# A change to a kernel

A Trainium2 kernel in raw Bass. Each change is traced through the code before it is run; then its result is given, and at the end why.

## The inputs

From the reference program:

~~~python
D_MODEL = 1024
BATCH = 1
SEQ = 256
DEPTH = 2
GRID_W = 64
CTX_LEN = 256
N_EVEN = (DEPTH + 1) // 2
N_ODD = DEPTH // 2
EPS = 1e-6
ROPE_HEAD_DIM = 64
ROPE_FREQS = ROPE_HEAD_DIM // 4
ROPE_BASE = 10000.0
SC_WIDTH = D_MODEL // 2
DA_HEADS = 4
DA_HEAD_DIM = ROPE_HEAD_DIM
DA_V_DIM = 2 * DA_HEAD_DIM
DA_QK_WIDTH = DA_HEADS * 2 * DA_HEAD_DIM
DA_WIDTH = DA_HEADS * DA_V_DIM
Q_BLOCK = 128
EVEN_SPLITS = (SC_WIDTH, 2 * SC_WIDTH, 3 * SC_WIDTH, 3 * SC_WIDTH + DA_QK_WIDTH, 3 * SC_WIDTH + 2 * DA_QK_WIDTH)
EVEN_IN = 3 * SC_WIDTH + 2 * DA_QK_WIDTH + DA_WIDTH
EVEN_OUT = SC_WIDTH + DA_WIDTH
POOL_WINDOWS = (2, 4, 8, 16)
POOL_RADII = tuple(w // 2 for w in POOL_WINDOWS)
POOL_GROUPS = 4
POOL_WIDTH = D_MODEL // 2
POOL_GROUP_DIM = POOL_WIDTH // POOL_GROUPS
RET_HEADS = 4
RET_QK_DIM = ROPE_HEAD_DIM
RET_V_DIM = 2 * RET_QK_DIM
RET_QK_WIDTH = RET_HEADS * RET_QK_DIM
RET_WIDTH = RET_HEADS * RET_V_DIM
RET_CHUNK = 128
ODD_OUT = POOL_WIDTH + RET_WIDTH
TOP_K = 4
def setup_inputs(seed=0):
    out = dict(first_inputs(seed))
    for name, value in second_inputs(seed + 1).items():
        if name != "x":
            out[name + "_2"] = value
    return out
def setup_inputs(seed=0):
    import zlib
    import numpy as np
    out = dict(_drawn_inputs(seed))
    spreads = {}
    factors = {'da_q_norm': 5.52,
     'da_k_norm': 4.811,
     'da_lq1': 7.666,
     'da_lk1': 8.0,
     'da_lq2': 6.449,
     'da_lk2': 8.0,
     'da_subln_g': 2.728,
     'pool_scale': 3.641,
     'ret_gn_g': 6.269,
     'ffn_conv_b': 8.0,
     'g_post_mix_2': 2.937,
     'attn_norm_w_2': 2.945,
     'hgrn_lb_2': 3.703,
     'hgrn_norm_w_2': 6.402,
     'g_post_ffn_2': 4.393,
     'b_router_2': 4.231,
     'b_gu_2': 8.0,
     'b_down_2': 8.0}
    for name, (base, spread) in spreads.items():
        noise = np.random.default_rng([zlib.crc32(name.encode()), seed]).standard_normal(out[name].shape)
        drawn = base * np.exp(spread * noise) if base else spread * noise
        out[name] = __import__('jax').numpy.asarray(drawn.astype(out[name].dtype))
    for name, factor in factors.items():
        out[name] = (out[name] * factor).astype(out[name].dtype)
    return out
~~~

## The kernel

This version passes the check below. Parts that the changes do not touch are left out, as marked.

~~~python
from contextlib import ExitStack
import numpy as np
import concourse.bass as bass
from concourse import mybir
ALU = mybir.AluOpType
ACT = mybir.ActivationFunctionType
AX = mybir.AxisListType
F32 = mybir.dt.float32
I32 = mybir.dt.int32
P = 128
D = 1024
DC = D // P
S = 256
T2 = 512
FFN = 2816
FC = FFN // P
EPS = 1e-6
LAM0 = 0.2
NE = 32
# ... lines 20 to 25 stand in the diff
HC = 32
VEC = [("cin", 16), ("c2", 8), ("mod_b0", 48), ("n1_0", 8), ("n2_0", 8), ("scw", 12), ("qg", 1), ("kg", 1),
       ("lq1", 1), ("lk1", 1), ("lq2", 1), ("lk2", 1), ("subln", 1), ("hlb", 8),
       ("mod_b1", 48), ("mod_b2", 48), ("n1_1", 8), ("n2_1", 8),
       ("pscale", 4), ("decf", 4), ("decb", 4), ("gng", 1),
# ... lines 31 to 33 left out
TAB = [("ones", 256), ("eps", 1), ("ident", 128), ("bd64", 128), ("rot", 128), ("cos", 256), ("sin", 256),
       ("tri", 128), ("hmask", 128), ("rbase", 256), ("iota", 2 * CAP), ("bidx", MAXB + 1),
       ("hreset", 256), ("fold4", NE), ("fold", 64)]
LATE = [("lncnt", 512), ("invc", 1024)]
def offsets(spec):
    at, out = 0, {}
    for name, n in spec:
        out[name] = (at, n)
        at += n
    return out, at
VOFF, NV = offsets(VEC)
TOFF, NT = offsets(TAB)
VLATE, TLATE = VOFF["mod_b1"][0], TOFF["tri"][0]
def tables():
    t = {}
    p = np.arange(P)
    t["ident"] = np.eye(P)
    t["ones"] = np.ones((P, 2 * P))
# ... lines 52 to 74 left out
    t["iota"] = np.broadcast_to(np.arange(2 * CAP) % CAP, (P, 2 * CAP))
    t["bidx"] = np.broadcast_to(np.arange(MAXB + 1), (P, MAXB + 1))
# ... lines 77 to 81 left out
            for spec in (TAB, LATE)]
def program(nc, xin, vec, tab, late, brouter, mod_w, ev_w_in, ev_w_out, od_w_in, od_w_out, pool_w,
            ffn_w_up, ffn_w_down, w_ada, w_in2, w_out2, w_router, w_gu, w_down, out):
    with ExitStack() as ctx:
        def sb(name, shape, dt=F32):
# ... lines 87 to 96 stand in the diff
        modv = sb("modv", [P, 3, 48, 2])
        gsc = sb("gsc", [P, 6, DC, 2])
        cs = sb("cs", [P, DC, 32])
        sel = sb("sel", [P, 64])
        sm = sb("sm", [P, 128])
        brow = sb("brow", [1, NE])
        rows = sb("rows", [P, 2, 256])
        topi = sb("topi", [P, 8], mybir.dt.uint32)
        wr = sb("wr", [P, DC, NE])
        itab = rows.rearrange("p a b -> p (a b)")[:, 0:3 * (MAXB + 1)].bitcast(I32).rearrange("p (r b) -> p r b", r=3)
        bank = [ctx.enter_context(nc.psum_tensor(f"bank{i}", [P, 512], F32)) for i in range(8)]
        def V(name, a=0, b=None):
            at, n = VOFF[name]
            return vecs[:, at + a:at + (n if b is None else b)]
        def V1(name, i=0):
            return V(name, i, i + 1)
        def C(name, a=0, b=None):
            at, n = TOFF[name]
            return tabs[:, at + a:at + (n if b is None else b)]
        ident, ones, bd64, rotm = C("ident"), C("ones", 0, P), C("bd64"), C("rot")
        def late_row(i):
            return xT[:, i, S:T2]
# ... lines 119 to 131 left out
        w_full = [sem(f"w_full{i}") for i in range(RING)]
        w_used = sem("w_used")
        names = {}
        def G(name):
            if name not in names:
                names[name] = sem(name)
            return names[name]
# ... lines 139 to 142 left out
        places = []
        ring_now = [RING]
        ring_use = [[0, -1] for _ in range(RING)]
        def place():
            i = min(range(ring_now[0]), key=lambda i: ring_use[i][1])
            uses, last = ring_use[i]
            ring_use[i] = [uses + 1, len(places)]
            places.append((i, uses, last))
            return i, uses
        def full(eng, key):
            b, n = turn[key]
            eng.wait_ge(bank_full[b], n + 1)
            return bank[b]
# ... lines 156 to 158 left out
        def release(ins, key):
            ins.then_inc(bank_free[turn[key][0]], 1)
# ... lines 161 to 195 left out
        AM = [half(41), half(47)]
        ST = [[big[:, 21 + n // 4, P * (n % 4):P * (n % 4) + P] for n in range(8)],
# ... lines 198 to 200 left out
            q0 = 64 * (hs[0] % 2)
            return tiles[q0:q0 + 64, hs[0] // 2:hs[0] // 2 + len(hs), P * qt:P * qt + P]
        def a2_turned(c):
            return (0, 1, 2, 3) if c < 2 else (0, 1, 4, 5)
        def a2_stat(u):
# ... lines 206 to 215 stand in the diff
        GL = big[:, 6, :]
        LI = big[:, 7, :]
        SI = big[:, 8, :]
        AV = big[:, 9, :]
        AC = big[:, 10, :]
# ... lines 221 to 228 stand in the diff
        posn = big[:, 13, 0:64].rearrange("p (t e) -> p t e", t=2)
        gate = big[:, 13, 64:128].rearrange("p (t e) -> p t e", t=2)
        offt = big[:, 13, 128:128 + MAXB + 1]
        lg = big[:, 13, 192:256].rearrange("p (t e) -> p t e", t=2)
        lr = big[:, 13, 256:320].rearrange("p (t e) -> p t e", t=2)
        msk = big[:, 13, 320:384].rearrange("p (t e) -> p t e", t=2)
        cum = big[:, 13, 384:416]
# ... lines 236 to 244 stand in the diff
                for i in range(4)]
        WSUM = [wring[:, NARROW + 2 + i, :].rearrange("p (t k n) -> p t k n", t=4, k=4) for i in range(2)]
        PART = [[wring[:, NARROW + 4, 768 * i + S * x:768 * i + S * x + S] for x in range(3)] for i in range(2)]
        COUT = [tmp[:, 4:6, :], big[:, 22:24, :]]
        PRODUCTS = {}
        order = 0
        for i in range(NPAIR + 1):
            for name in (("first", "t4", "t2", "t1", "b21", "t3") if i == 0 else
                         ("first", "b22", "t2", "t1", "b21", "t3", "t4")):
# ... lines 254 to 257 left out
        def pair_banks(i, half):
            return [bank[4 * (i % 2) + x][:, 0:half] for x in range(4)]
        PAIR_SLOT = {}
        SUMMED = [(0, 5)] + [(1, part) for part in range(5)] + [(2, 1), (2, 2)]
        at_half = [wring[:, NARROW + i // 2, D * (i % 2):D * (i % 2) + D] for i in range(10)]
        MODW = at_half[0:3]
        LATEW, LATE_SUM = [wring[:, 9, 0:D], wring[:, 9, D:], wring[:, 10, 0:D]], [wring[:, 11, 0:D], wring[:, 11, D:]]
        ACC = [at_half[6:8], at_half[3:5], at_half[5:7], at_half[7:8], at_half[8:9], at_half[9:10],
# ... lines 266 to 272 left out
        MOE = {}
# ... lines 274 to 277 left out
        def _(pe):
            pending = [0]
            def mm(o, l, r, start, stop, inc=None):
                ins = pe.matmul(o, l, r, start=start, stop=stop, skip_group_check=True)
                if inc is not None:
                    ins.then_inc(inc, 1)
                elif pending[0]:
                    ins.then_inc(w_used, 1)
                    pending[0] -= 1
                return ins
            def claim(key, b=None):
                if b is None:
# ... lines 290 to 295 left out
                return bank[b], bank_full[b]
            def slot(src):
                stream.append(src)
                i, uses = place()
                pe.wait_ge(w_full[i], 16 * (uses + 1))
                return wring[:, i, :]
            def done():
                pending[0] += 1
            def stat(key, mat, srcs, waits):
                bk, fl = claim(key)
                for i, s in enumerate(srcs):
                    waits(i)
                    last = i == len(srcs) - 1
                    mm(bk[:, 0:s.shape[-1]], mat, s, i == 0, last, fl if last else None)
            def norm(n):
                T = NORM[n][2]
                stat(("stat", n), ones, [hT[:, c, 0:T] for c in range(DC)],
# ... lines 313 to 324 left out
            def modulation(m, part):
                w = (mod_w[0], mod_w[1], w_ada[0])[m].rearrange("(p t) n -> p t n", t=8)
                bk, fl = claim(("mr", m, part), 7)
                for s in range(4):
                    ws = slot((w[:, 2 * s:2 * s + 2, D * part:D * part + D], 2048)).rearrange("p (k n) -> p k n", k=2)
# ... lines 330 to 335 left out
            def reduce(m, part):
                i = SUMMED.index((m, part))
                ws = ACC[i]
# ... lines 339 to 354 left out
            def project(keys, src, n, T, wait=True, first=0, tok0=0):
                ws = slot(src).rearrange("p (k n) -> p k n", k=8)
# ... lines 357 to 364 left out
            def project_rows(tag, w, c0, n, tiles, cols=range(2)):
                for s in cols:
                    ws = slot(colsrc(w, c0 + 256 * s)).rearrange("p (k n) -> p k n", k=8)
# ... lines 368 to 374 left out
            def contract(tag, w, srcs, T, waits, behind=None, between=None):
                ng = (len(srcs) + 7) // 8
                for pair in range(4):
                    b2 = [claim((tag, 2 * pair + cc)) for cc in range(2)]
                    for g in range(ng):
                        k0, k1 = 8 * g, min(8 * g + 8, len(srcs))
                        ws = slot(colsrc(w, 256 * pair, 256, k0, k1)).rearrange("p (k n) -> p k n", n=256)
# ... lines 382 to 393 left out
            def ffn_seven(l, T):
                n, half = 1 + 2 * l, T // 2
                norm(n)
                own = {}
# ... lines 398 to 538 left out
            def fill(u, held):
                ws = held.rearrange("p (k n) -> p k n", k=8)
# ... lines 541 to 566 left out
            for h in range(4):
                stat(("os", h), ones, [hT[:, h, :]], lambda i: pe.wait_ge(G("o_squared"), h + 1))
# ... lines 569 to 617 left out
            ws = slot((pool_w[0].rearrange("g c d -> c g d"), 512))
# ... lines 619 to 658 left out
            def a_pv(pair):
# ... lines 660 to 663 left out
                for i in range(len(hs)):
                    for kt in range(qt + 1):
                        for u, (bk, fl) in zip(pair, bks):
                            h = A2[u][1][i]
                            q0 = 64 * (h % 2)
                            at = P * (i * (qt + 1) + kt)
# ... lines 670 to 678 left out
            def hgrn_in(h):
# ... lines 680 to 684 left out
                for g in range(4):
                    bk, fl = claim(("dl", h, g))
                    ns = [n for n in (g, g + 4) if n < 7]
                    for n in ns:
                        mm(bk[:, P * (n // 4):P * (n // 4) + P],
# ... lines 690 to 692 left out
            def hgrn_out(h):
# ... lines 694 to 696 left out
                for tt in range(2):
                    mm(bk[:, P * tt:P * tt + P], IR[tt][:, P * h:P * h + P], AM[h % 2][:, P * tt:P * tt + P],
                       tt == 0, False)
                for n in range(1, 8):
                    mm(bk[:, HC * n:HC * n + HC], ST[h % 2][n], QE[h][:, HC * n:HC * n + HC],
# ... lines 702 to 731 left out
            for h in range(4):
                stat(("or2", h), ones, [hT[:, 4 + h, 0:S]], lambda i: freed(pe, ("or", h)))
            contract("wo2", w_out2[0], CAT2, S, lambda k: pe.wait_ge(G("cat2"), k + 1))
            stat("post", ones, [hT[:, c, 0:S] for c in range(DC)], lambda c: freed(pe, ("wo2", c)))
# ... lines 736 to 738 left out
            for i in range(4):
                for q in range(4):
                    ins = mm(bk[NE * q:NE * q + NE, P * i:P * i + P], V("bgu")[:, 4 * q + i::16], ident, i == 0, i == 3)
            ins.then_inc(fl, 1)
            bk, fl = claim("bd")
            for i in range(2):
                for r in range(4):
                    ins = mm(bk[NE * r:NE * r + NE, P * i:P * i + P], V("bdn")[:, 2 * r + i::8], ident, i == 0, i == 1)
# ... lines 747 to 750 left out
            for k in range(DC):
                s = k % 4
                hwait(5, k)
                mm(bk[NE * s:NE * s + NE, 0:S], wr[:, k, :], hT[:, k, 0:S], k < 4, k >= 4, fl if k == DC - 1 else None)
            freed(pe, "lp")
            for tt in range(2):
                bk, fl = claim(("lg", tt))
                mm(bk[:, 0:NE], LP[:, P * tt:P * tt + P], C("fold4"), True, False)
                mm(bk[:, 0:NE], ones[0:1, :], brow[0:1, :], False, True, fl)
            def turn_h2(tt):
                for g in range(2):
                    bk, fl = claim(("h2", tt, g), 6 + g)
                    for i in range(4):
                        ins = pe.transpose(bk[:, P * i:P * i + P], hT[:, 4 * g + i, P * tt:P * tt + P], ident)
# ... lines 765 to 768 left out
            for tt in range(2):
                bk, fl = claim(("rank", tt))
                mm(bk[:, 0:NE], C("tri"), msk[:, tt, :], True, tt == 0, fl if tt == 0 else None)
                if tt:
                    mm(bk[:, 0:NE], ones, msk[:, 0, :], False, True, fl)
            bk, fl = claim("count")
            for tt in range(2):
                mm(bk[:, 0:NE], ones, msk[:, tt, :], tt == 0, tt == 1, fl if tt else None)
# ... lines 777 to 783 stand in the diff
                for r in range(4):
                    ins = mm(bk[NE * r:NE * r + NE, P * tt:P * tt + P], gate[:, tt, :], ident, tt == 0, tt == 1)
            ins.then_inc(fl, 1)
            base = len(stream)
# ... lines 788 to 796 stand in the diff
                if inc is not None:
                    ins.then_inc(inc, 1)
            def halves(bk, i):
                return bk[CAP * i:CAP * i + CAP, :]
            def kchunk(x, k):
                at = P * (k % 4) + CAP * (k // 4)
                return x[:, at:at + CAP]
            def gather(sels, inc):
                pe.wait_ge(G("m_sel"), sels)
# ... lines 806 to 812 stand in the diff
                    ins = pe.transpose(dst[:, P * c:P * c + P], src[:, P * c:P * c + P], ident)
                ins.then_inc(inc, 1)
            def turn_act(hf):
                for c in (2 * hf, 2 * hf + 1):
                    at = 256 * (c // 2) + c % 2
                    ins = pe.transpose(bank[6 + c // 2][:, P * c:P * c + P], AV[:, at:at + 255:2], ident)
                    if c % 2:
                        ins.then_inc(G("m_at"), 1)
            def token_ids(sels, inc):
                pe.wait_ge(G("m_sel"), sels)
                for tt in range(2):
                    xmm(bank[7][0:1, 0:CAP], IDS[:, tt:tt + 1], SEL[:, tt, :], tt == 0, tt == 1,
                        G("m_rows") if tt else inc)
            def bias():
# ... lines 827 to 835 stand in the diff
                            inc = G("m_glu") if q == 1 else G("m_lin")
                        elif t < 7 and q == 3:
                            inc = G("moe_used")
                        elif t == 0 and q == 0:
                            inc = first
                        xmm(halves(bank[4 + q // 2], q % 2), kchunk(XG, t), ws[:, T2 * q:T2 * q + T2], False, t == 7, inc)
            def down(e, n, ss=range(4)):
                for s in ss:
                    if s < 2:
                        pe.wait_ge(G("m_ac"), 2 * n + s - 1)
                    ws = wslot(GUC + s, e).rearrange("p (j n) -> p j n", j=2)
                    for j in range(2):
                        k = 2 * s + j
                        for i in range(2):
                            last = j == 1 and i == 1
                            xmm(halves(bank[6], i), kchunk(AC, k), ws[:, j, T2 * i:T2 * i + T2], k == 0, k == 7,
                                (G("m_y") if s == 3 else G("moe_used")) if last else None)
            def scatter(inc=None, halfway=None):
                for c4 in range(4):
                    if c4 == 2 and halfway:
                        halfway()
                    for i in range(2):
                        c = 4 * i + c4
                        xmm(bank[c // 2][:, S * (c % 2):S * (c % 2) + S],
                            YK[CAP * i:CAP * i + CAP, P * c4:P * c4 + P], SGT[CAP * i:CAP * i + CAP, :],
# ... lines 861 to 866 left out
            nblk = pe.value_load(itab[0:1, 2, MAXB:MAXB + 1], min_val=NE, max_val=MAXB - 1)
            pe.wait_ge(G("m_rows_out"), 1)
            flip(bank[7], XS, 4, G("m_x"))
# ... lines 870 to 872 left out
            gate_up(range(8), 0)
            gather(2, G("moe_used"))
# ... lines 875 to 877 left out
            for i in range(2):
                for r in range(4):
                    of = slice(NE * r, NE * r + NE)
                    xmm(accs[r][:, S * i:S * i + S], BD[of, P * i:P * i + P], GT[of, :], i == 0, True)
# ... lines 882 to 884 left out
            flip(bank[7], XS, 4, G("m_x"))
# ... lines 886 to 888 left out
            pe.wait_ge(G("m_oh"), 2)
            bias()
            down(0, 1, range(2))
            token_ids(3, None)
            down(0, 1, range(2, 4))
# ... lines 894 to 903 stand in the diff
                    pe.wait_ge(G("m_oh"), b + 2)
                    pe.wait_ge(G("m_lin_in"), b + 1)
                pe.wait_ge(G("m_yk"), b)
                scatter(None, banks_read)
                bias()
# ... lines 909 to 915 left out
            flip(bank[7], SGS.rearrange("p t s -> p (t s)"), 2, G("m_gt"))
# ... lines 917 to 920 left out
            for n, c in enumerate((0, 1, 2, 3, 6, 7, 4, 5)):
# ... lines 922 to 925 left out
                mm(bank[4][:, 0:S], ones, hT[:, c, 0:S], n == 0, n == DC - 1, G("fin_stat") if n == DC - 1 else None)
        @block.scalar
        def _(act):
            chain = [0]
            def link(ins):
                chain[0] += 1
                ins.then_inc(G("act_chain"), 1)
                act.wait_ge(G("act_chain"), chain[0])
            def A(o, i, f, **kw):
                return act.activation(o, i, f, **kw)
            def rstd(key, o, n, width):
                bk = full(act, key)
                r = A(o, bk[:, 0:width], ACT.Ln, scale=1.0 / n, bias=C("eps"))
# ... lines 939 to 943 left out
            def norm_root(n, ready):
# ... lines 945 to 947 left out
                for c in range(DC):
                    ready(c)
                    A(hT[:, c, 0:T], xT[:, c, 0:T], ACT.Square).then_inc(G("x_squared"), 1)
# ... lines 951 to 967 left out
            def ffn_seven(l, T):
                half = T // 2
                for i in range(NPAIR + 1):
                    if i < NPAIR:
                        act.wait_ge(G(f"st_prod{l}"), PRODUCTS[i, "first"])
                        if i >= 2:
                            act.wait_ge(G(f"st_c22{l}"), i - 1)
                        A(PART[i % 2][0][:, 0:half], pair_banks(i, half)[0], ACT.Copy).then_inc(G(f"st_p1{l}"), 1)
# ... lines 976 to 985 left out
                    if i < NPAIR:
# ... lines 987 to 992 left out
                        A(COUT[i % 2][:, 0, 0:half], pair_banks(i, half)[0], ACT.Copy).then_inc(G(f"st_c11{l}"), 1)
# ... lines 994 to 1090 left out
            act.dma_start(xT[:, 2:DC, S:T2], late.rearrange("p (k s) -> p k s", s=S)).then_inc(G("late_loaded"), 16)
            link(A(sm[:, 24:32], vecs[:, VOFF["decf"][0]:VOFF["decf"][0] + 8], ACT.Exp))
            link(A(sm[:, 24:32], sm[:, 24:32], ACT.Copy, scale=-1.0))
            def decay(h):
# ... lines 1095 to 1099 left out
                A(EXPB, DISTB, ACT.Exp, scale=sm[:, 28 + h:29 + h]).then_inc(G("decays"), 1)
# ... lines 1101 to 1133 left out
            A(sm[:, 32:36], sm[:, 32:36], ACT.Sigmoid).then_inc(G("lb"), 1)
# ... lines 1135 to 1164 left out
            def a_exp(u):
                qt, hs = A2[u]
                w = P * (qt + 1)
                st = a2_stat(u)
                act.wait_ge(G("a_max"), u + 1)
                for i in range(len(hs)):
                    ins = A(tmp[:, u % 4, w * i:w * i + w], tmp[:, u % 4, w * i:w * i + w], ACT.Exp,
                            bias=st[:, i:i + 1], accum_out=st[:, 4 + i:5 + i])
                ins.then_inc(G("a_exp"), 1)
            def a_copy(u):
# ... lines 1175 to 1177 left out
                release(A(tmp[:, 4 + u % 2, :], bk[:, :], ACT.Copy), ("apt", u))
            def a_take(u):
# ... lines 1180 to 1183 left out
                A(a2_heads(OA_ALL, u), o, ACT.Copy)
                release(A(a2_heads(hT[:, :, S:T2], u), o, ACT.Square), ("ao", u))
            def copy_kdt(h):
# ... lines 1187 to 1189 left out
                release(A(KDT[h % 2], bk[:, 0:S], ACT.Copy), ("kdt", h))
            def take_or(h):
                bk = full(act, ("or", h))
                A(OR[h], bk[:, 0:S], ACT.Copy)
# ... lines 1194 to 1229 left out
            for c in range(DC):
                bk = full(act, ("wo2", c))
                A(Y2[c], bk[:, 0:S], ACT.Copy, scale=pgain[:, c:c + 1])
# ... lines 1233 to 1236 left out
            release(A(BG, bk[:, :], ACT.Copy), "bg")
            bk = full(act, "bd")
            release(A(BD, bk[:, 0:S], ACT.Copy), "bd")
            norm(5, lambda c: act.wait_ge(G("x_mixed"), c + 1))
            bk = full(act, "lp")
            release(A(LP, bk[:, 0:S], ACT.Copy), "lp")
# ... lines 1243 to 1249 stand in the diff
                A(rt[:, 32 * tt:32 * tt + 32], lg[:, tt, :], ACT.Exp, bias=sm[:, 104 + tt:105 + tt]).then_inc(G("gate_exp"), 1)
            take_h2(1)
            bk = full(act, "gt")
            release(A(GT, bk[:, 0:S], ACT.Copy), "gt")
            def take_rows_x(n):
                act.wait_ge(G("m_rows"), n)
                A(XS, bank[7][:, :], ACT.Copy).then_inc(G("m_rows_out"), 1)
            def take_columns(n):
                act.wait_ge(G("m_xn"), n - 2)
                act.wait_ge(G("m_lin"), n - 1)
                A(XG, XN, ACT.Copy).then_inc(G("m_xg"), 1)
            def sig(n):
                act.wait_ge(G("m_glu_in"), n)
                A(SI, GL, ACT.Sigmoid, scale=1.702).then_inc(G("m_sig"), 1)
            def take_act(n):
# ... lines 1265 to 1270 stand in the diff
            act.wait_ge(G("tables"), 2)
            nblk = act.value_load(itab[0:1, 2, MAXB:MAXB + 1], min_val=NE, max_val=MAXB - 1)
# ... lines 1273 to 1284 stand in the diff
            for c in range(6):
                A(hT[:, c, 0:S], bank[c // 2][:, S * (c % 2):S * (c % 2) + S], ACT.Square).then_inc(G("fin_sq_act"), 1)
            act.wait_ge(G("fin_stat"), 1)
            link(A(tmp[:, 0, 0:S], bank[4][:, 0:S], ACT.Ln, scale=1.0 / D, bias=C("eps")))
            A(tmp[:, 0, 0:S], tmp[:, 0, 0:S], ACT.Exp, scale=-0.5).then_inc(G("fin_rstd"), 1)
        @block.vector
        def _(dve):
            chain = [0]
            v = dve
            def link(ins):
                chain[0] += 1
                ins.then_inc(G("dve_chain"), 1)
                dve.wait_ge(G("dve_chain"), chain[0])
            def TT(o, a, b, op):
                return v.tensor_tensor(o, a, b, op)
            def TS(o, a, s1, s2, op0, op1=None):
                return v.tensor_scalar(o, a, s1, s2, op0, op1) if op1 is not None else v.tensor_scalar(o, a, s1, None, op0)
# ... lines 1302 to 1319 left out
            def norm(n):
                T = NORM[n][2]
                dve.wait_ge(G("rstd"), n + 1)
                for c in range(DC):
                    TT(hT[:, c, 0:T], xT[:, c, 0:T], tmp[:, 0, 0:T], MUL).then_inc(G("x_scaled"), 1)
            def residual(tag, m, part, T):
                for c in range(DC):
                    bk = full(dve, (tag, c))
                    for hf in range(T // S):
                        ins = STT(xT[:, c, S * hf:S * hf + S], bk[:, S * hf:S * hf + S],
                                  modv[:, m, 8 * part + c, hf:hf + 1], xT[:, c, S * hf:S * hf + S], MUL, ADD)
# ... lines 1331 to 1333 left out
            def accumulate(m, part, ts=range(8)):
                i = SUMMED.index((m, part))
                for t in ts:
# ... lines 1337 to 1346 left out
            def residual_pair(tag, m, part, pair, T):
                for c in (2 * pair, 2 * pair + 1):
                    bk = full(dve, (tag, c))
                    for hf in range(T // S):
                        ins = STT(xT[:, c, S * hf:S * hf + S], bk[:, S * hf:S * hf + S],
                                  modv[:, m, 8 * part + c, hf:hf + 1], xT[:, c, S * hf:S * hf + S], MUL, ADD)
                    release(ins, (tag, c))
            def weight_sums(l, i):
                at, uses, last = places[PAIR_SLOT[l, i]]
                ws = wring[:, at, :].rearrange("p (k n) -> p k n", k=8)
                b11, b12, b21, b22 = ws[:, 0:4, 0:P], ws[:, 0:4, P:], ws[:, 4:8, 0:P], ws[:, 4:8, P:]
                t1, t2, t3, t4 = (WSUM[i % 2][:, t] for t in range(4))
                dve.wait_ge(w_full[at], 16 * (uses + 1))
# ... lines 1360 to 1457 left out
            TT(sm[0:64, 1:2], V("lq2")[0:64], V("lk2")[0:64], MUL).then_inc(G("lam_prod"), 1)
            TT(sm[:, 32:36], V("hlb", 0, 4), V("hlb", 4, 8), SUB).then_inc(G("lb_diff"), 1)
# ... lines 1460 to 1464 left out
            TS(sm[:, 4:5], sm[:, 2:3], sm[:, 3:4], LAM0, SUB, ADD).then_inc(G("lam"), 1)
# ... lines 1466 to 1483 left out
            def att_max(u):
# ... lines 1485 to 1491 left out
                TS(sm[:, o:o + 2], sm[:, o + 6:o + 8], -0.125, None, MUL).then_inc(G("att_max"), 1)
            def att_p(u):
# ... lines 1494 to 1496 left out
                e0, e1 = tmp[:, 2 * (u % 2), 0:w], tmp[:, 2 * (u % 2) + 1, 0:w]
# ... lines 1498 to 1501 left out
                STT(e0, e0, sm[:, o + 4:o + 5], e1, MUL, SUB).then_inc(G("att_p"), 1)
# ... lines 1503 to 1574 left out
                link(v.tensor_tensor_scan(cs_, C("ones"), RCAT[g], 0.0, MUL, ADD))
# ... lines 1576 to 1593 left out
            TS(sm[:, 36:40], sm[:, 32:36], -1.0, 1.0, MUL, ADD).then_inc(G("lb_rest"), 1)
            norm(4)
            dve.wait_ge(G("lb_rest"), 1)
            for h in range(4):
                freed(dve, ("frg", h))
                TS(KD[h], KE[h], sm[:, 36 + h:37 + h], sm[:, 32 + h:33 + h], MUL, ADD).then_inc(G("forget"), 1)
# ... lines 1600 to 1610 left out
            def gates(h):
# ... lines 1612 to 1616 left out
                TS(sm[:, 120:121], sm[:, 32:33], 1.0, None, MUL).then_inc(G("g_ready"), 1)
            def a_max(u):
                qt, hs = A2[u]
                n, w = len(hs), P * (qt + 1)
                st = a2_stat(u)
# ... lines 1622 to 1629 left out
                TS(st[:, 0:n], st[:, 4:4 + n], -1.0, None, MUL).then_inc(G("a_max"), 1)
            def a_p(u):
                qt, hs = A2[u]
                n, w = len(hs), P * (qt + 1)
                st = a2_stat(u)
# ... lines 1635 to 1637 left out
                TT(t, t, st[:, 0:n].unsqueeze(2).to_broadcast([P, n, w]), MUL).then_inc(G("a_p"), 1)
            def hgrn_states(h):
# ... lines 1640 to 1642 left out
                am, st = AM[h % 2], ST[h % 2]
# ... lines 1644 to 1646 left out
                for n in range(7):
                    bk = full(dve, ("dl", h, n % 4))
                    d = bk[:, P * (n // 4):P * (n // 4) + P]
                    if n == 0:
                        ins = v.tensor_copy(st[1], d)
                    else:
                        ins = STT(st[n + 1], st[n], DECAY(h)[:, n:n + 1], d, MUL, ADD)
# ... lines 1654 to 1658 left out
                TS(sm[:, 121:122], sm[:, 32:33], 1.0, None, MUL).then_inc(G("states"), 1)
# ... lines 1660 to 1691 left out
            for c in range(DC):
                link(TT(Y2[c], Y2[c], tmp[:, 0, 0:S], MUL))
                TT(xT[:, c, 0:S], xT[:, c, 0:S], Y2[c], ADD).then_inc(G("x_mixed"), 1)
            norm(5)
            top = sm[:, 40:56]
            idxf = sm[:, 56:64]
            for tt in range(2):
# ... lines 1699 to 1703 left out
                link(TS(sm[:, 104 + tt:105 + tt], top[:, 8 * tt:8 * tt + 1], -1.0, None, MUL))
                link(v.tensor_copy(idxf, topi[:, 0:8]))
                link(TS(msk[:, tt, :], C("iota", 0, NE), idxf[:, 0:1], None, ALU.is_equal))
                for i in range(1, 4):
                    ins = STT(msk[:, tt, :], C("iota", 0, NE), idxf[:, i:i + 1], msk[:, tt, :], ALU.is_equal, ADD)
# ... lines 1709 to 1712 left out
                TS(sm[:, 122:123], sm[:, 32:33], 1.0, None, MUL).then_inc(G("neg_top"), 1)
# ... lines 1714 to 1721 left out
            link(TS(nb, bk[:, 0:NE], float(CAP), 1.0, ALU.is_gt, ADD))
            for i in range(2, 4):
                ins = STT(nb, bk[:, 0:NE], float(CAP * i), nb, ALU.is_gt, ADD)
# ... lines 1725 to 1728 left out
            link(v.tensor_tensor_scan(cum, C("ones", 0, NE), nb, 0.0, MUL, ADD))
            minus_p = C("rbase", 0, 1)
            link(TS(le, cum, minus_p, 0.0, ADD, ALU.is_le))
            link(TT(le2, le, cum, MUL))
            v.tensor_reduce(col[:, 0:1], le, AX.X, ADD)
# ... lines 1734 to 1741 stand in the diff
            TS(itab[:, 1, 0:NE], cum, -1.0, None, ADD)
            link(v.tensor_copy(itab[:, 2, MAXB:MAXB + 1], cum[:, NE - 1:NE]))
            TS(sm[:, 123:124], sm[:, 32:33], 1.0, None, MUL).then_inc(G("tables"), 1)
            for tt in range(2):
                dve.wait_ge(G("gate_exp"), tt + 1)
                link(v.tensor_tensor_reduce(out=gate[:, tt, :], in0=rt[:, 32 * tt:32 * tt + 32], in1=msk[:, tt, :],
                                            scale=1.0, scalar=0.0, op0=MUL, op1=ADD,
                                            accum_out=sm[:, 106 + tt:107 + tt]))
                link(v.reciprocal(sm[:, 108 + tt:109 + tt], sm[:, 106 + tt:107 + tt]))
                link(TS(gate[:, tt, :], gate[:, tt, :], sm[:, 108 + tt:109 + tt], None, MUL))
# ... lines 1752 to 1757 stand in the diff
            def select(e, b):
                for tt in range(2):
                    ins = TS(SEL[:, tt, :], C("iota", 0, CAP), offt[:, bass.ds(b, 1)], posn[:, tt, bass.ds(e, 1)], ADD,
                             ALU.is_equal)
                ins.then_inc(G("m_sel"), 1)
            def one_hot(e):
                one = C("fold").rearrange("p (l e) -> p l e", l=2)[:, :, bass.ds(e, 1)]
                v.tensor_copy(OH, one.to_broadcast([P, 2, CAP])).then_inc(G("m_oh"), 1)
            def gselect(e, b, n):
                for tt in range(2):
                    ins = TS(SGS[:, tt, :], C("iota"), offt[:, bass.ds(b, 1)], posn[:, tt, bass.ds(e, 1)], ADD,
                             ALU.is_equal)
                ins.then_inc(G("m_gs_raw"), 1)
                dve.wait_ge(G("m_gs_raw"), n)
                for tt in range(2):
                    ins = TS(SGS[:, tt, :], SGS[:, tt, :], gate[:, tt, bass.ds(e, 1)], None, MUL)
                ins.then_inc(G("m_gs"), 1)
            def take_x(n):
                dve.wait_ge(G("m_x"), n)
                v.tensor_copy(XG, bank[7][:, :]).then_inc(G("m_xg"), 1)
            def activate(n, e):
                dve.wait_ge(G("m_glu"), n)
                TS(GL, bank[4][:, :], 7.0, None, ALU.min).then_inc(G("m_glu_in"), 1)
                one_hot(e)
                dve.wait_ge(G("m_lin"), n)
                TS(LI, bank[5][:, :], 7.0, -7.0, ALU.min, ALU.max).then_inc(G("m_lin_in"), 1)
# ... lines 1784 to 1788 left out
                TT(AV, LI, SI, MUL).then_inc(G("m_act"), 1)
            def take_ids(n, held):
                dve.wait_ge(G("m_rows"), n + 1)
                if held is not None:
                    dve.wait_ge(G("m_xn"), held)
                v.tensor_copy(ITOK[0:1, :], bank[7][0:1, 0:CAP]).then_inc(G("m_tok"), 1)
            def take_y(n):
                dve.wait_ge(G("m_y"), n)
                v.tensor_copy(YK, bank[6][:, :]).then_inc(G("m_yk"), 1)
            dve.wait_ge(G("tables"), 2)
            nblk = dve.value_load(itab[0:1, 2, MAXB:MAXB + 1], min_val=NE, max_val=MAXB - 1)
            one_hot(0)
            select(0, 0)
            e1 = dve.value_load(itab[0:1, 0, 1:2], min_val=0, max_val=NE - 1)
            dve.wait_ge(G("m_rows"), 1)
            select(e1, 1)
            take_x(1)
            activate(1, e1)
            e2 = dve.value_load(itab[0:1, 0, 2:3], min_val=0, max_val=NE - 1)
# ... lines 1808 to 1811 left out
            with dve.Fori(1, nblk) as b:
                ep = dve.value_load(itab[0:1, 0, bass.ds(b - 1, 1)], min_val=0, max_val=NE - 1)
                en = dve.value_load(itab[0:1, 0, bass.ds(b + 1, 1)], min_val=0, max_val=NE - 1)
                es = dve.value_load(itab[0:1, 0, bass.ds(b + 2, 1)], min_val=0, max_val=NE - 1)
# ... lines 1816 to 1819 left out
                activate(b + 1, en)
                take_ids(b + 2, b)
            fgain = sm[:, 112:120]
            TT(fgain, V("gqf"), modv[:, 2, 40:48, 0], MUL)
            el = dve.value_load(itab[0:1, 0, bass.ds(nblk - 1, 1)], min_val=0, max_val=NE - 1)
# ... lines 1825 to 1832 stand in the diff
                ins = STT(YF[c], bank[c // 2][:, S * (c % 2):S * (c % 2) + S], fgain[:, c:c + 1], tmp[:, 0, 0:S], MUL, MUL)
                if c < DC - 1:
                    ins.then_inc(G("y_final"), 1)
                else:
                    link(ins)
                    TT(xT[:, c, 0:S], xT[:, c, 0:S], YF[c], ADD).then_inc(G("x_last"), 1)
        @block.gpsimd
        def _(pool):
            source = hT.rearrange("p (i c) t -> p i c t", i=2)
            target = XN.rearrange("p (c i s) -> p i c s", c=4, i=2)
            pool.wait_ge(G("tables"), 2)
            nblk = pool.value_load(itab[0:1, 2, MAXB:MAXB + 1], min_val=NE, max_val=MAXB - 1)
            with pool.Fori(1, nblk) as b:
                pool.wait_ge(G("m_tok"), b)
                pool.wait_ge(G("m_xg"), b + 1)
                pool.tensor_tensor(PACE, IDS[0:1, 0:1], IDS[0:1, 1:2], ALU.add)
                for g in range(CAP // 16):
                    _, toks = nc.values_load_multi_w_load_instructions(
                        ITOK[0:1, 16 * g:16 * g + 16], engines=[pool.engine], min_val=0, max_val=S - 1,
                        skip_runtime_bounds_check_because="each is 0 or the number of one token, below S")
                    for i, t in enumerate(toks):
                        s = 16 * g + i
                        ins = pool.tensor_copy(target[:, :, :, s:s + 1], source[:, :, :, bass.ds(t, 1)])
                ins.then_inc(G("m_xn"), 1)
            for c in range(DC - 1):
                pool.wait_ge(G("y_final"), c + 1)
                pool.tensor_tensor(xT[:, c, 0:S], xT[:, c, 0:S], YF[c], ALU.add).then_inc(G("x_final"), 1)
        @block.sync
# ... lines 1861 to 1871 stand in the diff
                    sp.wait_ge(w_used, min(last + 1, n))
                if last == PAIR_SLOT["back", 0]:
                    for part in range(5):
                        full(sp, ("mr", 1, part))
                if last == PAIR_SLOT["back", 1]:
                    full(sp, ("mr", 2, 1))
                    full(sp, ("mr", 2, 2))
            def load_mod(n):
                m, part = SUMMED[n // 8]
                t = n % 8
                if n == 0:
                    sp.wait_ge(w_used, PAIR_SLOT["free"])
                if n == 8:
                    sp.wait_ge(G("st_prod0"), PRODUCTS[NPAIR - 1, "b22"])
                    sp.wait_ge(G("st_out0"), NPAIR)
                if n == 48:
                    sp.wait_ge(G("st_prod1"), PRODUCTS[NPAIR - 1, "b22"])
                    sp.wait_ge(G("st_out1"), NPAIR)
                if n >= 3:
                    sp.wait_ge(G("mod_acc"), summed[n - 2])
                w = (mod_w[0], mod_w[1], w_ada[0])[m].rearrange("(p t) n -> p t n", t=8)
                sp.dma_start(mod_tile(n), w[:, t, D * part:D * part + D]).then_inc(G(f"modw_in{n % 3}"), 16)
            at = PAIR_SLOT["down", 0] + NARROW - 1
            beside = {PAIR_SLOT["out"] + NARROW - 1: range(0, 8), at: range(8, 16), at + 1: range(16, 28),
                      at + 2: range(28, 38), at + 3: range(38, 48), PAIR_SLOT["down", 1] + NARROW - 1: range(48, 56),
                      PAIR_SLOT["down", 1] + NARROW: range(56, 64)}
            for n, (src, w) in enumerate(stream):
                wait_free(n)
                load(n, src, w)
                for k in beside.get(n, ()):
                    load_mod(k)
            def expert(s, e):
# ... lines 1904 to 1921 stand in the diff
            sp.wait_ge(G("stored"), 16 * DC)
def columns(a):
    return np.asarray(a).reshape(-1, P).T
def kernel(**inputs):
    import concourse.bacc as _bacc
# ... lines 1927 to 1964 left out
~~~

## The check

Each version is built for the chip and then run in the instruction-level simulator with its race detector on. The run must end, and the outputs must be finite and agree with the reference within bounds. A version can fail by a data race, a semaphore race, a deadlock, NaN or inf, wrong values, a read of memory that it has not written, or a refusal by the build. The simulator fills memory that was never written with NaN and refuses most reads of bytes that still belong to an earlier tile. The race detector takes semaphore waits and drains, with what follows from them, as order. Queue order serves between TensorE's matmuls and transposes, except in the row-tile case below; on another engine it does not order a compute instruction's write after an earlier compute instruction's read, whatever the distance. It also counts as data races, when nothing orders them, two engines on one PSUM bank and 32-partition quadrant, reads included; two matmuls from different row tiles of one tiling mode into one bank and quadrant; and two Pool instructions in which different Q7 cores both read or both write the same 16 partitions, the cores being counted from each operand's start partition. A wait on an engine's compute instruction covers its earlier compute instructions. Most reads of SBUF or PSUM bytes last written under another tensor's name are refused, padding included.

## Change 1, to the kernel above

~~~diff
--- before.py
+++ after.py
@@ -20,6 +20,7 @@
 CAP = 64
 MAXB = S * 4 // CAP + NE
 RING = 12
+AHEAD = 3
 NARROW = 7
 SLOT = 2048
 GUC = 8
@@ -87,10 +88,11 @@
             return ctx.enter_context(nc.sbuf_tensor(name, shape, dt))
         def sem(name):
             return ctx.enter_context(nc.semaphore(name))
-        wring = sb("wring", [P, RING, SLOT])
+        mem = sb("mem", [P, 24 * T2 + RING * SLOT])
+        big = mem[:, 0:24 * T2].rearrange("p (a b) -> p a b", b=T2)
+        wring = mem[:, 24 * T2:].rearrange("p (a b) -> p a b", b=SLOT)
         xT = sb("xT", [P, DC, T2])
         hT = sb("hT", [P, DC, T2])
-        big = sb("big", [P, 24, T2])
         tmp = sb("tmp", [P, 6, T2])
         vecs = sb("vecs", [P, NV])
         tabs = sb("tabs", [P, NT])
@@ -206,10 +208,11 @@
             return sm[:, 8 * (u % 4):8 * (u % 4) + 8]
         def DECAY(h):
             return sm[:, 64 + 8 * h:72 + 8 * h]
-        H2 = big[:, 0:4, :].rearrange("p a b -> p (a b)").rearrange("p (t d) -> p t d", t=2)
+        STAGE_AT = [T2 * 16, T2 * 20, 0]
+        STAGE = [mem[:, at:at + SLOT] for at in STAGE_AT]
         XS = big[:, 4, :]
         XG = big[:, 5, :]
-        XN = big[:, 20, :]
+        XN = XS
         IDS = big[:, 14, 2 * NE + 4:2 * NE + 6]
         PACE = big[0:1, 14, 2 * NE + 6:2 * NE + 7]
         ITOK = rows.rearrange("p a b -> p (a b)")[:, 512 - CAP:512].bitcast(I32)
@@ -221,8 +224,8 @@
         YK = big[:, 11, :]
         SGT = big[:, 12, 0:S]
         SEL = big[:, 12, S:S + 2 * CAP].rearrange("p (t s) -> p t s", t=2)
-        SGS = big[:, 23, 0:4 * CAP].rearrange("p (t s) -> p t s", t=2)
-        OH = big[:, 23, 4 * CAP:6 * CAP].rearrange("p (l s) -> p l s", l=2)
+        SGS = big[:, 15, 0:4 * CAP].rearrange("p (t s) -> p t s", t=2)
+        OH = big[:, 15, 4 * CAP:6 * CAP].rearrange("p (l s) -> p l s", l=2)
         BG = tmp[:, 1, :]
         BD = tmp[:, 2, 0:S]
         GT = tmp[:, 4, 0:S]
@@ -236,9 +239,12 @@
         rt = big[:, 13, 416:512]
         le = big[:, 14, 0:NE]
         le2 = big[:, 14, NE:2 * NE]
-        col = big[:, 14, 2 * NE:2 * NE + 3]
-        diag = big[:, 15, 0:2 * (MAXB + 1)]
+        col = big[:, 14, 2 * NE:2 * NE + 4]
+        ends = big[:, 14, 2 * NE + 8:3 * NE + 8]
+        diag = big[:, 14, 128:128 + 3 * (MAXB + 1)]
         LP = GL[:, 0:S]
+        def h2(tt, g):
+            return xT[:, 4 * tt + 2 * g:4 * tt + 2 * g + 2, S:T2]
         pgain = sm[:, 112:120]
         NPAIR = FC
         HSUM = [wring[:, NARROW + i // 2, 1024 * (i % 2):1024 * (i % 2) + 1024].rearrange("p (k s) -> p k s", k=4)
@@ -777,7 +783,7 @@
             turn_h2(1)
             pe.wait_ge(G("diag"), 1)
             bk, fl = claim("tab")
-            mm(bk[:, 0:2 * (MAXB + 1)], ones, diag, True, True, fl)
+            mm(bk[:, 0:3 * (MAXB + 1)], ones, diag, True, True, fl)
             pe.wait_ge(G("gates"), 1)
             bk, fl = claim("gt")
             for tt in range(2):
@@ -788,9 +794,14 @@
             MOE["slot0"] = base
             for s in range(RING):
                 place()
-            def wslot(s, e):
+            def wslot(s, e, b=None):
                 i, uses, last = places[base + s]
-                pe.wait_ge(w_full[i], e * 16 + 16 * (uses + 1))
+                if s >= AHEAD:
+                    pe.wait_ge(w_full[i], e * 16 + 16 * (uses + 1))
+                elif b is None:
+                    pe.wait_ge(G(f"m_stage{s}"), 16)
+                else:
+                    pe.wait_ge(G("m_staged"), b * AHEAD + (s + 1 - AHEAD))
                 return wring[:, i, :]
             def xmm(o, l, r, start, stop, inc=None):
                 ins = pe.matmul(o, l, r, start=start, stop=stop, skip_group_check=True)
@@ -806,7 +817,7 @@
                 for tt in range(2):
                     for i in range(2):
                         last = tt == 1 and i == 1
-                        xmm(halves(bank[7], i), SEL[:, tt, :], H2[:, tt, T2 * i:T2 * i + T2], tt == 0, tt == 1,
+                        xmm(halves(bank[7], i).rearrange("p (a b) -> p a b", b=S), SEL[:, tt, :], h2(tt, i), tt == 0, tt == 1,
                             G("m_rows") if last else inc if (tt == 0 and i == 0) else None)
             def flip(dst, src, n, inc):
                 for c in range(n):
@@ -827,9 +838,9 @@
                 for hf, i in ((0, 0), (1, 1), (0, 1), (1, 0)):
                     rows_of = slice(64 * hf, 64 * hf + 64)
                     xmm(halves(bank[4 + hf], i), OH[rows_of, i, :], BG[rows_of, :], True, False)
-            def gate_up(ts, e, first=None):
+            def gate_up(ts, e, first=None, b=None):
                 for t in ts:
-                    ws = wslot(t, e)
+                    ws = wslot(t, e, b)
                     for q in range(4):
                         inc = None
                         if t == 7 and q % 2:
@@ -894,10 +905,10 @@
             with pe.Fori(1, nblk) as b:
                 e = pe.value_load(itab[0:1, 0, bass.ds(b, 1)], min_val=0, max_val=NE - 1)
                 pe.wait_ge(G("m_xg"), b + 1)
-                gate_up(range(2), e, G("moe_used"))
+                gate_up(range(2), e, G("moe_used"), b)
                 pe.wait_ge(G("m_gs"), b)
                 flip(bank[7], SGS.rearrange("p t s -> p (t s)"), 2, G("m_gt"))
-                gate_up(range(2, 8), e)
+                gate_up(range(2, 8), e, None, b)
                 pe.wait_ge(G("m_sgt"), b)
                 token_ids(b + 3, G("moe_used"))
                 def banks_read():
@@ -1243,7 +1254,7 @@
             def take_h2(tt):
                 for g in range(2):
                     bk = full(act, ("h2", tt, g))
-                    release(A(H2[:, tt, T2 * g:T2 * g + T2], bk[:, :], ACT.Copy), ("h2", tt, g))
+                    release(A(h2(tt, g), bk[:, :].rearrange("p (a b) -> p a b", b=S), ACT.Copy), ("h2", tt, g))
             take_h2(0)
             for tt in range(2):
                 act.wait_ge(G("neg_top"), tt + 1)
@@ -1265,6 +1276,16 @@
                 for hf in range(2):
                     act.wait_ge(G("m_at"), 2 * n + hf - 1)
                     A(AC[:, S * hf:S * hf + S], bank[6 + hf][:, S * hf:S * hf + S], ACT.Copy).then_inc(G("m_ac"), 1)
+            def stage(b, nxt, keep):
+                for s in range(AHEAD):
+                    act.wait_ge(G(f"m_stage{s}"), nxt * 16 + 16)
+                act.wait_ge(G("moe_used"), b * RING + AHEAD)
+                A(PACE, IDS[0:1, 0:1], ACT.Copy)
+                for s in range(AHEAD):
+                    i = places[MOE["slot0"] + s][0]
+                    own = 24 * T2 + SLOT * i
+                    A(wring[:, i, :], mem[:, bass.ds(keep * (own - STAGE_AT[s]) + STAGE_AT[s], SLOT)],
+                      ACT.Copy).then_inc(G("m_staged"), 1)
             def take_g(n):
                 act.wait_ge(G("m_gt"), n)
                 A(SGT, bank[7][:, 0:S], ACT.Copy).then_inc(G("m_sgt"), 1)
@@ -1273,12 +1294,18 @@
             take_rows_x(1)
             sig(1)
             take_rows_x(2)
+            e1 = act.value_load(itab[0:1, 0, 1:2], min_val=0, max_val=NE - 1)
+            keep0 = act.value_load(itab[0:1, 2, 0:1], min_val=0, max_val=1)
             take_act(1)
+            stage(0, e1, keep0)
             with act.Fori(1, nblk) as b:
+                nxt = act.value_load(itab[0:1, 0, bass.ds(b + 1, 1)], min_val=0, max_val=NE - 1)
+                keep = act.value_load(itab[0:1, 2, bass.ds(b, 1)], min_val=0, max_val=1)
                 take_g(b)
                 sig(b + 1)
                 take_columns(b + 2)
                 take_act(b + 1)
+                stage(b, nxt, keep)
             take_g(nblk)
             logs()
             act.wait_ge(G("moe_done"), 1)
@@ -1734,8 +1761,13 @@
             link(v.tensor_reduce(col[:, 1:2], le2, AX.X, ALU.max))
             TS(col[:, 0:1], col[:, 0:1], float(NE - 1), None, ALU.min)
             link(TS(col[:, 2:3], col[:, 1:2], minus_p, -float(CAP), ADD, MUL))
+            TS(ends, cum, minus_p, 1.0, ADD, ALU.is_equal).then_inc(G("ends"), 1)
+            dve.wait_ge(G("ends"), 1)
+            link(v.tensor_reduce(col[:, 3:4], ends, AX.X, ADD))
+            link(TS(col[:, 3:4], col[:, 3:4], -1.0, 1.0, MUL, ADD))
+            TS(diag[:, 2 * (MAXB + 1):], C("ident", 0, MAXB + 1), col[:, 3:4], None, MUL)
             TS(diag[:, 0:MAXB + 1], C("ident", 0, MAXB + 1), col[:, 0:1], None, MUL)
-            link(TS(diag[:, MAXB + 1:], C("ident", 0, MAXB + 1), col[:, 2:3], None, MUL))
+            link(TS(diag[:, MAXB + 1:2 * (MAXB + 1)], C("ident", 0, MAXB + 1), col[:, 2:3], None, MUL))
             TS(sm[:, 126:127], sm[:, 32:33], 1.0, None, MUL).then_inc(G("diag"), 1)
             for tt in range(2):
                 TS(IDS[:, tt:tt + 1], minus_p, -1.0, float(P * tt), MUL, ADD)
@@ -1752,6 +1784,7 @@
             TS(sm[:, 125:126], sm[:, 32:33], 1.0, None, MUL).then_inc(G("gates"), 1)
             bk = full(dve, "tab")
             v.tensor_copy(itab[:, 0, :], bk[:, 0:MAXB + 1])
+            v.tensor_copy(itab[:, 2, 0:MAXB], bk[:, 2 * (MAXB + 1):2 * (MAXB + 1) + MAXB])
             release(v.tensor_copy(offt, bk[:, MAXB + 1:2 * (MAXB + 1)]), "tab")
             freed(dve, "tab")
             TS(sm[:, 124:125], sm[:, 32:33], 1.0, None, MUL).then_inc(G("tables"), 1)
@@ -1825,8 +1858,8 @@
             gselect(el, nblk - 1, nblk)
             take_y(nblk)
             dve.wait_ge(G("moe_done"), 1)
-            link(v.tensor_copy(big[:, 19, :], bank[3][:, :]))
-            y = big[:, 19, :].rearrange("p (c s) -> p c s", s=S)
+            link(v.tensor_copy(SI, bank[3][:, :]))
+            y = SI.rearrange("p (c s) -> p c s", s=S)
             TT(hT[:, 6:8, 0:S], y, y, MUL).then_inc(G("fin_sq_dve"), 1)
             dve.wait_ge(G("fin_rstd"), 1)
             for c in range(DC):
@@ -1861,11 +1894,11 @@
         def _(sp):
             sp.dma_start(xT[:, :, :], xin).then_inc(G("x_loaded"), 16)
             n0 = MOE["slot0"]
-            def load(n, src, w):
+            def load(n, src, w, landed=None):
                 i = places[n][0]
                 sp.dma_start(wring[:, i, 0:w] if len(src.shape) == 2 else
                              wring[:, i, 0:w].rearrange("p (k n) -> p k n", k=src.shape[1]),
-                             src).then_inc(w_full[i], 16)
+                             src).then_inc(landed or w_full[i], 16)
             def wait_free(n):
                 i, uses, last = places[n]
                 if last >= 0:
@@ -1904,18 +1937,29 @@
                 if s < GUC:
                     return w_gu[0, e, P * s:P * s + P, :]
                 return w_down[0, e, 256 * (s - GUC):256 * (s - GUC) + 256, :].rearrange("(p j) n -> p j n", p=P)
+            def expert_at(s, e):
+                return (w_gu[0, bass.ds(e, 1), P * s:P * s + P, :].rearrange("a p n -> p (a n)") if s < GUC else
+                        w_down[0, bass.ds(e, 1), 256 * (s - GUC):256 * (s - GUC) + 256, :].rearrange(
+                            "a (p j) n -> p j (a n)", p=P))
             for s in range(RING):
                 wait_free(n0 + s)
-                load(n0 + s, expert(s, 0), SLOT)
+                load(n0 + s, expert(s, 0), SLOT, G(f"m_stage{s}") if s < AHEAD else None)
+            sp.wait_ge(G("x_mixed"), DC)
+            for s in range(AHEAD):
+                sp.dma_start(STAGE[s], expert(s, 1)).then_inc(G(f"m_stage{s}"), 16)
             sp.wait_ge(G("tables"), 1)
-            with sp.Fori(1, NE) as e:
+            with sp.Fori(1, NE - 1) as e:
                 c = sp.value_load(itab[0:1, 1, bass.ds(e - 1, 1)], min_val=0, max_val=MAXB - 2)
-                for s in range(RING):
+                for s in range(AHEAD, RING):
                     sp.wait_ge(G("moe_used"), c * RING + (s + 1))
-                    src = (w_gu[0, bass.ds(e, 1), P * s:P * s + P, :].rearrange("a p n -> p (a n)") if s < GUC else
-                           w_down[0, bass.ds(e, 1), 256 * (s - GUC):256 * (s - GUC) + 256, :].rearrange(
-                               "a (p j) n -> p j (a n)", p=P))
-                    load(n0 + s, src, SLOT)
+                    load(n0 + s, expert_at(s, e), SLOT)
+                for s in range(AHEAD):
+                    sp.wait_ge(G("m_staged"), c * AHEAD + (s + 1))
+                    sp.dma_start(STAGE[s], expert_at(s, e + 1)).then_inc(G(f"m_stage{s}"), 16)
+            c = sp.value_load(itab[0:1, 1, NE - 2:NE - 1], min_val=0, max_val=MAXB - 2)
+            for s in range(AHEAD, RING):
+                sp.wait_ge(G("moe_used"), c * RING + (s + 1))
+                load(n0 + s, expert(s, NE - 1), SLOT)
             for c in range(DC):
                 sp.wait_ge(G("x_final") if c < DC - 1 else G("x_last"), c + 1 if c < DC - 1 else 1)
                 sp.dma_start(out[P * c:P * c + P, :], xT[:, c, 0:S]).then_inc(G("stored"), 16)
~~~

### Trace

1. Hunks in order.
- `AHEAD = 3` is added. `big` and `wring` become views of one tensor `mem`, same total size.
- `STAGE` takes big rows 16-19, 20-23 and 0-3. `H2` moves to `xT[..., S:T2]` as `h2(tt, g)`. `XN` becomes `XS`.
- `SGS` and `OH` go to row 15, `diag` to row 14, with `col[3]` and `ends` new.
- The `tab` matmul grows to 147 columns.
- `wslot` waits on `m_stage{s}` or `m_staged` for slots 0-2. `gather` reads `h2`, and `gate_up` takes `b`.
- ScalarE gains `stage()`, a write of `PACE` and three copies per block. VectorE computes `keep` into itab row 2.
- The final `y` moves to `SI`.
- Sync loads expert 0 slots 0-2 under `m_stage{s}`, stages expert 1, then stages e+1 in the loop.

2. Layout of row 14. `le` is 0-31, `le2` 32-63, `col` 64-67, `IDS` 68-69, `PACE` 70, `ends` 72-103, `diag` 128-274. Nothing overlaps. The matmul writes 147 fp32 columns, within the 512 of a bank.

3. Is `keep` right? `TS(ends, cum, minus_p, 1.0, ADD, ALU.is_equal)`, with `minus_p` read as -p, marks p = cum-1, the last block of an expert. Summed and inverted, `keep[b]` is 0 when block b is last and 1 otherwise. Row 2 columns 0-47 receive it, and column 48 keeps `nblk`. The copies precede the second `tables` increment, and ScalarE waits for `tables` 2. This closes.

4. Counts of `m_stage{s}`. Expert 0 gives 16, expert 1 gives 32, and iteration e gives 16(e+2), so e=30 gives 512. `stage` waits for `nxt * 16 + 16`. For the last block, `nxt` is clamped to 31 by `float(NE - 1)`, so the wait is 512 and is reached. There is no hang here.

5. Counts of `m_staged`. `stage(b)` raises it to 3b+3. PE at block b, slot s, waits for 3b+s-2, which is copy s of `stage(b-1)`. For b=1, s=0 that is 1. Sync waits for 3c+s+1, where c is the last block of expert e-1. That copy moved expert e out of STAGE, so the refill follows its reader. For `keep`=1 the copy runs from own slot to own slot, and STAGE is not read.

6. Is the ring slot free when `stage(b)` writes it? It waits for `moe_used` at 12b+3. Within block b, `first` brings the count to 12b, and t=0,1,2 at q=3 bring it to 12b+3. All readers of slots 0-2 are done.

7. Can sync and ScalarE block each other? Sync iteration e waits for block c to be used. The last such increment comes with block c+1's first matmul, which needs `stage(c)`, which needs expert e, staged an iteration earlier. No cycle appears.

8. Is the first use of `m_stage{s}` single-valued? Sync issues
`load(n0 + s, expert(s, 0), SLOT, G(f"m_stage{s}") if s < AHEAD else None)`,
waits only for `x_mixed` at 8, then issues
`sp.dma_start(STAGE[s], expert(s, 1)).then_inc(G(f"m_stage{s}"), 16)`.
PE's first block waits with `pe.wait_ge(G(f"m_stage{s}"), 16)`. Does any wait place the landing of expert 0 before the issue of expert 1? `x_mixed` comes from VectorE after the `wo2` and `post` work, none of which reads expert slots. The `wait_free` calls for slots 3-11 wait on `w_used`, which counts uses of earlier stream entries. Nothing printed waits on `m_stage` before `gate_up(range(8), 0)`, which comes later. So both DMAs may be in flight on one semaphore, and a value of 16 can be made of increments from either. The Trainium skill's DMA page warns of exactly this: two in-flight DMAs sharing a semaphore can satisfy an early wait, and the same queue gives no completion order. PE's wait for 16 is therefore ambiguous, and expert 0's data may not have landed when it passes. This is a semaphore race.

9. Do later rounds repeat it? The DMA for expert e+1 is issued after `m_staged` of expert e's copy, which followed the full 16(e+1). Those rounds are sound, so only the first pair is open. The passing code's `w_full[i]` reloads follow a `w_used` or `moe_used` wait whose reader had waited on the earlier load.

10. `PACE` has two writers: `pool.tensor_tensor(PACE, ...)` and the new `A(PACE, IDS[0:1, 0:1], ACT.Copy)`. Are they ordered? `stage(b)` follows `take_columns(b+2)`, which waits for `m_xn` at b, so Pool iteration b is before it. Pool iteration b+1 waits for `m_xg` at b+2, incremented by `take_columns(b+2)`, ahead of `stage(b)` in ScalarE's stream. It also waits for `m_tok` at b+1, which comes from `take_ids(b + 2, b)` on VectorE after PE's `token_ids`. That PE chain covers `stage(b-1)` only.

11. Concretely, Pool iteration 2 waits for `m_xg` 3 and `m_tok` 2. ScalarE's `stage(1)` writes `PACE` after `take_act(2)` and `moe_used` 15. Neither side waits on the other, so two engines write the same four bytes unordered. This is a data race, met in the block loop, after PE's first `m_stage` wait.

12. Remaining places. `XN = XS`: Pool iteration 1 waits for `m_xg` 2, which follows the second flip of `XS`, as far as lines are printed. `h2` occupies the upper half of `xT`, whose late tables belong to earlier phases. Earlier owners of rows 0-3 and 16-23 are mostly left out; the `x_mixed` wait covers VectorE's work up to that point. The ScalarE copies use SBUF on both sides with legal partitions.

13. Weighing. Two faults stand on printed lines. The earlier is the wait for 16 on `m_stage{s}` while expert 0's load and expert 1's staging share the semaphore. The later is the unordered double write of `PACE`. Both hold on any schedule as missing order. The forecast is a semaphore race, with the data race on `PACE` as the alternative should same-queue DMA increments count as ordered.

Verdict before the run: it fails with a semaphore race (chance of passing: 7 in 100).

### Result

The version failed with a semaphore race.

~~~text
SemaphoreRace: PE (I-4461) waits for semaphore $178 m_stage0 >= 16, which can be met by SP (I-10012) (incremented it to 16) and also by SP (I-10036) (incremented it to 32): on hardware the wait may pass after either.
~~~

## Trying a fix

Step 8 found it: PE (I-4461) waits for m_stage0 >= 16, which expert 0's load (I-10012) meets and expert 1's staging (I-10036) also raises. Sync must wait for 16 before staging. PACE, steps 10 and 11, needs a word only ScalarE writes; column 71 is free.

~~~diff
--- before.py
+++ after.py
@@ -1281,5 +1281,5 @@
                     act.wait_ge(G(f"m_stage{s}"), nxt * 16 + 16)
                 act.wait_ge(G("moe_used"), b * RING + AHEAD)
-                A(PACE, IDS[0:1, 0:1], ACT.Copy)
+                A(big[0:1, 14, 2 * NE + 7:2 * NE + 8], IDS[0:1, 0:1], ACT.Copy)
                 for s in range(AHEAD):
                     i = places[MOE["slot0"] + s][0]
@@ -1947,4 +1947,5 @@
             sp.wait_ge(G("x_mixed"), DC)
             for s in range(AHEAD):
+                sp.wait_ge(G(f"m_stage{s}"), 16)
                 sp.dma_start(STAGE[s], expert(s, 1)).then_inc(G(f"m_stage{s}"), 16)
             sp.wait_ge(G("tables"), 1)
~~~

Expert 1's increments now follow the full 16 that PE counts, and also the 16 that `stage(0)` counts if block 1 still belongs to expert 0. The wait cannot hang, since its load is already issued. ScalarE's word at column 71 lies between `PACE` and `ends`, and successive writes are ordered through `m_staged` and `moe_used`. The remaining risk is an earlier owner of the staging rows or of the late half of `xT`, on left-out lines. A pass is likely. Chance of passing: 82 in 100.

The patched version passed the check.

The run confirms that the semaphore race is gone; the patched version was not run on a chip. The new wait cures the fault and keeps the staging. It gives up one overlap: expert 1's copy for a slot is no longer issued while expert 0's load for that slot is in flight. A separate semaphore for expert 0 should also serve, if the counts that `stage()` waits for are lowered by 16 to match; that was not run. The `PACE` hunk was not tested alone, so its need is not proven.

## Why change 1 failed

The rule is the check's: a wait that different increments can meet is a semaphore race, unless the uncounted one is ordered after the wait or after the increments that it counted. Before the change each ring slot had its own `w_full[i]`, and a reload followed a reader that had already waited for the earlier load.

A chip could be harmed: the Trainium skill's page on DMA says that two DMAs in flight on one semaphore can fill an early wait, since each engine posts its own +1. PE could then read stale weights. Work between the two issues may make that rare, but it does not order them; this was not run on a chip.

The trace in hindsight. Step 8 decided it, and step 9 holds in limiting the fault to the first pair. The counts in steps 4 and 5 hold. The second fault, `PACE` in steps 10 and 11, is not settled by the runs: the first message stops earlier, and the patched version mends both places at once. On the printed lines it is likely real. The counts of `m_xg` and `m_tok` there lean on a `take_x(2)` and a first `take_ids` in left-out lines. Step 12 left the earlier owners of the staging rows open; the patched version passed with those rows unchanged.

To carry over. When a change puts a slot's first load and a later prefetch on one semaphore, and a wait counts the first alone, check that something waits for the first DMA's full count before the second is issued; a wait on another engine's progress does it where that progress itself came after a wait for that full count, as `m_staged` does in the later rounds and `x_mixed` does not.
